# A change to a kernel

A Trainium2 kernel in raw Bass. Each change is traced through the code before it is run; then its result is given, and at the end why.

## The inputs

From the reference program:

~~~python
D_MODEL = 1024
BATCH = 1
SEQ = 256
DEPTH = 2
N_META = 16
Q_BLOCK = 128
ROPE_THETA = 500000.0
RMS_EPS = 1e-6
MLA_HEADS = 8
MLA_NOPE = 64
MLA_ROPE = 32
MLA_V = 64
MLA_Q_RANK = 384
MLA_KV_RANK = 256
DIFF_HEADS = 4
DIFF_DH = 64
DIFF_ROPE = DIFF_DH // 4
D_FF = -(-(8 * D_MODEL) // (3 * 256)) * 256
COL_Q_LAT = MLA_Q_RANK
COL_KV_LAT = MLA_KV_RANK
COL_K_ROPE = MLA_ROPE
COL_DIFF_Q = DIFF_HEADS * 2 * DIFF_DH
COL_DIFF_K = DIFF_HEADS * 2 * DIFF_DH
COL_DIFF_V = DIFF_HEADS * 2 * DIFF_DH
COL_GATE_A = D_MODEL
COL_GATE_B = D_MODEL
IN_COLS = COL_Q_LAT + COL_KV_LAT + COL_K_ROPE + COL_DIFF_Q + COL_DIFF_K + COL_DIFF_V + COL_GATE_A + COL_GATE_B
kernel_name = "hybrid_mla_diffattn_gated_block"
_drawn_inputs = setup_inputs
def setup_inputs(seed: int = 0) -> dict:
    key = jax.random.key(seed)
    ks = jax.random.split(key, 20)
    f32 = jnp.float32
    def w(k, shape, fan_in):
        return jax.random.normal(k, shape, f32) * (fan_in ** -0.5)
    def gain(k, shape):
        return 1.0 + 0.02 * jax.random.normal(k, shape, f32)
    return {
        "x": jax.random.normal(ks[0], (BATCH, SEQ, D_MODEL), f32),
        "meta_tokens": jax.random.normal(ks[1], (N_META, D_MODEL), f32),
        "norm_mix_pre": gain(ks[2], (DEPTH, D_MODEL)),
        "norm_mix_post": gain(ks[3], (DEPTH, D_MODEL)),
        "norm_ffn_pre": gain(ks[4], (DEPTH, D_MODEL)),
        "norm_ffn_post": gain(ks[5], (DEPTH, D_MODEL)),
        "w_in": w(ks[6], (DEPTH, D_MODEL, IN_COLS), D_MODEL),
        "mla_q_norm": gain(ks[7], (DEPTH, MLA_Q_RANK)),
        "mla_kv_norm": gain(ks[8], (DEPTH, MLA_KV_RANK)),
        "mla_w_uq": w(ks[9], (DEPTH, MLA_Q_RANK, MLA_HEADS * (MLA_NOPE + MLA_ROPE)), MLA_Q_RANK),
        "mla_w_ukv": w(ks[10], (DEPTH, MLA_KV_RANK, MLA_HEADS * (MLA_NOPE + MLA_V)), MLA_KV_RANK),
        "w_o_mla": w(ks[11], (DEPTH, MLA_HEADS * MLA_V, D_MODEL), MLA_HEADS * MLA_V),
        "diff_lambda": 0.1 * jax.random.normal(ks[12], (DEPTH, 4, DIFF_DH), f32),
        "diff_subln": gain(ks[13], (DEPTH, 2 * DIFF_DH)),
        "w_o_diff": w(ks[14], (DEPTH, DIFF_HEADS * 2 * DIFF_DH, D_MODEL), DIFF_HEADS * 2 * DIFF_DH),
        "w_out": w(ks[15], (DEPTH, D_MODEL, D_MODEL), D_MODEL),
        "w_gate_up": w(ks[16], (DEPTH, D_MODEL, 2 * D_FF), D_MODEL),
        "w_down": w(ks[17], (DEPTH, D_FF, D_MODEL), D_FF),
    }
def setup_inputs(seed=0):
    import zlib
    import numpy as np
    out = dict(_drawn_inputs(seed))
    spreads = {}
    factors = {'norm_ffn_post': 3.379,
     'mla_q_norm': 8.0,
     'mla_kv_norm': 7.302,
     'diff_lambda': 8.0,
     'diff_subln': 7.788}
    for name, (base, spread) in spreads.items():
        noise = np.random.default_rng([zlib.crc32(name.encode()), seed]).standard_normal(out[name].shape)
        drawn = base * np.exp(spread * noise) if base else spread * noise
        out[name] = __import__('jax').numpy.asarray(drawn.astype(out[name].dtype))
    for name, factor in factors.items():
        out[name] = (out[name] * factor).astype(out[name].dtype)
    return out
~~~

## The kernel

This version passes the check below. Parts that the changes do not touch are left out, as marked.

~~~python
import concourse.bass as bass
from concourse import mybir
from contextlib import ExitStack
import math
import numpy as np
P = 128
D_MODEL, SEQ, DEPTH, N_META = 1024, 256, 2, 16
TOK = SEQ + N_META
MLA_HEADS, NOPE, ROPE, MLA_V = 8, 64, 32, 64
Q_RANK, KV_RANK = 384, 256
DIFF_HEADS, DIFF_DH = 4, 64
DIFF_ROPE = DIFF_DH // 4
# ... lines 13 to 15 left out
DIFF_SCALE = 1.0 / math.sqrt(DIFF_DH)
LAM_INIT = [0.8 - 0.6 * math.exp(-0.3 * l) for l in range(DEPTH)]
MASKED = -1e30
# ... lines 19 to 31 left out
B0, B1, A0, A1 = 0, 272, 272, 416
# ... lines 33 to 36 left out
UNITS = DIFF_HEADS + MLA_HEADS
MAPS = 2 * DIFF_HEADS + MLA_HEADS
PRODUCTS = DIFF_HEADS + MLA_HEADS // 2
def first_map(u):
    return 2 * u if u < DIFF_HEADS else u + DIFF_HEADS
MOVED = range(DIFF_HEADS, UNITS - 2)
SENDS = 4
FETCHES = 2
def moved_to(l, u):
    return len(MOVED) * l + u - MOVED[0] + 1
def pair_moved_to(l, u):
    return len(MOVED) // 2 * l + (u - MOVED[0]) // 2 + 1
def turned_to(l, u):
    return (UNITS - len(MOVED)) * l + (u if u < MOVED[0] else u - len(MOVED)) + 1
# ... lines 51 to 58 left out
PE_ADDS = {POST_MIX, POST_FFN, NORMS + POST_MIX, NORMS + POST_FFN}
LAST_NORM = NORMS * DEPTH - 1
CHUNKS = {PRE_MIX: KC, NQ: QC, NKV: KVC, POST_MIX: KC, PRE_FFN: KC, POST_FFN: KC}
# ... lines 62 to 69 left out
G_MIXPRE, G_MIXPOST, G_FFNPRE, G_FFNPOST, G_Q, G_KV, G_SUB = 0, 8, 16, 24, 32, 35, 37
# ... lines 71 to 81 left out
class Plan:
    def __init__(self):
# ... lines 84 to 105 left out
        self.bank, self.before = [], []
        last = {}
# ... lines 108 to 120 left out
        for l in range(DEPTH):
            for k in range(NORMS):
                if k in CHUNKS and (l or k != PRE_MIX):
                    K = l * NORMS + k
                    self.sq0[K], self.add0[K] = s, a
                    for c in range(1, CHUNKS[k]):
                        last = c == CHUNKS[k] - 1 and K in PE_ADDS
# ... lines 128 to 130 left out
                        users.append(("sum", K) if last else ("add", a))
                    s += CHUNKS[k]
def build_trunk(nc: bass.Bass, xT, x_rows, first_weights, weights, lam_in, consts, gain_rows, out):
    f32, f32r, bf16 = mybir.dt.float32, mybir.dt.float32r, mybir.dt.bfloat16
    ALU, ACT, AX = mybir.AluOpType, mybir.ActivationFunctionType, mybir.AxisListType
    plan = Plan()
    ctx = ExitStack()
    with ctx:
# ... lines 139 to 146 left out
        (w_raw, w_hi, w_lo, x_sb, hh, hl, y, rstd_h, rstd_q, acc, sq, rc_d, rs_d, rc_q, rs_q,
         cst, identb, maskb, small, pm_room, tres), at = place(base, [
# ... lines 149 to 151 left out
            ("rstd_h", [P, TOK], f32), ("rstd_q", [P, TOK], f32), ("acc", [P, 2, TOK], f32), ("sq", [P, 2, TOK], f32),
            ("rcos_d", [P, TOK], f32), ("rsin_d", [P, TOK], f32), ("rcos_q", [P, TOK], f32),
            ("rsin_q", [P, TOK], f32),
            ("cst", [P, C_ALL - 512 + 128], f32), ("identb", [P, P], bf16), ("maskb", [P, P], bf16),
            ("small", [P, 80], f32), ("pm_room", [P, 2, TOK], f32),
            ("tres", [P, TOK], f32)])
        (head_rstd,), _ = place(base + 4 * ((RAW + 2 * RING) * SLOT + GAIN_COLS + 4 * KC * TOK + 6 * TOK), [("head_rstd", [P, DIFF_HEADS * TOK], f32)])
        (e_second,), _ = place(base + 4 * ((RAW + 2 * RING) * SLOT + GAIN_COLS + 4 * KC * TOK + 2 * TOK), [("e_second", [P, 2, A1], f32)])
        assert _ <= base + 4 * ((RAW + 2 * RING) * SLOT + GAIN_COLS + 4 * KC * TOK + 6 * TOK)
        key_rotary_slots = [plan.slot[l, "lat", 5] for l in range(DEPTH)]
        kr_low, kr_sum = pm_room[0:ROPE, 0, :], pm_room[64:96, 1, :]
        lat_tmp_at = at - 4 * 3 * TOK
# ... lines 164 to 169 stand in the diff
            ("v_tok", [P, 3, 1024], f32), ("gates", [P, 16, TOK], f32)])
        gates_last_at = at - 4 * TOK
        k_t = nc.alloc_sbuf_tensor_at("k_t", [P, MLA_HEADS, TOK], f32, offset=base + 4 * ((RAW + 2 * RING) * SLOT + GAIN_COLS + 3 * KC * TOK))
        lat_at = at
        (lat_hi, lat_lo), at = place(lat_at, [("lat_hi", [P, QC + KVC, TOK], f32r), ("lat_lo", [P, QC + KVC, TOK], f32r)])
        (e_t, pt, ptm), _ = place(lat_at, [("e_t", [P, 2, E_COLS], f32), ("pt", [P, 2, N_META + PT_COLS], f32), ("ptm", [P, UNITS, 16], f32)])
        assert _ <= at
        v_at = at
        (kv_t, dv_t), at = place(v_at, [("kv_t", [P, MLA_HEADS, TOK], f32), ("dv_t", [P, DIFF_HEADS, TOK], f32)])
        (am_hi, am_lo, od), _ = place(v_at, [("am_hi", [P, 4, TOK], f32r), ("am_lo", [P, 4, TOK], f32r),
                                             ("od", [P, DIFF_HEADS, TOK], f32)])
        assert _ <= at
        (b_t,), at = place(at, [("b_t", [P, 4, TOK], f32)])
        (pt_a,), _ = place(base + 4 * ((RAW + 2 * RING) * SLOT + GAIN_COLS + 4 * KC * TOK + 6 * TOK), [("pt_a", [P, 2, N_META + PT_COLS], f32)])
        (pt_b0,), _ = place(lat_at + 4 * (2 * E_COLS + 2 * (N_META + PT_COLS) + 16 * UNITS), [("pt_b0", [P, N_META + PT_COLS], f32)])
        assert _ <= lat_at + 4 * 10 * TOK
        (pt_b1,), _ = place(lat_tmp_at + 4 * TOK, [("pt_b1", [P, N_META + PT_COLS], f32)])
        moved = nc.dram_tensor("moved", (DEPTH * len(MOVED) * A1, P), f32).ap()
        (pm,), _ = place(lat_tmp_at, [("pm", [16, 3, 256], f32)])
        (maskmb,), _ = place(gates_last_at, [("maskmb", [16, 256], bf16)])
# ... lines 190 to 192 left out
        (w_first,), _ = place(att0, [("w_first", [P, FIRST * SLOT], f32)])
        (x_tok, x_sq), _ = place(att0 + 4 * 16 * TOK, [("x_tok", [P, 3, D_MODEL], f32), ("x_sq", [P, 3, D_MODEL], f32)])
        dqk_at = att0 + 4 * MLA_HEADS * TOK
        (od_hi, od_lo), _ = place(dqk_at, [("od_hi", [P, 4, TOK], f32r), ("od_lo", [P, 4, TOK], f32r)])
        (ff_hi, ff_lo, gbuf, ubuf, sbuf_, pbuf), _ = place(att0, [
            ("ff_hi", [P, FC, TOK], f32r), ("ff_lo", [P, FC, TOK], f32r), ("gbuf", [P, 2, TOK], f32),
            ("ubuf", [P, 2, TOK], f32), ("sbuf", [P, 2, TOK], f32), ("pbuf", [P, 2, TOK], f32)])
        (gain_bc, r_tok), _ = place(_, [("gain_bc", [P, D_MODEL], f32), ("r_tok", [P, 2, D_MODEL], f32)])
        assert _ <= nc.sbuf_usable_end
        (o_tok, o_sq), _ = place(base + 4 * ((RAW + 2 * RING) * SLOT + GAIN_COLS + KC * TOK), [("o_tok", [P, 2, D_MODEL], f32), ("o_sq", [P, 2, D_MODEL], f32)])
        assert _ <= base + 4 * ((RAW + 2 * RING) * SLOT + GAIN_COLS + 3 * KC * TOK)
# ... lines 204 to 216 left out
        mx = [small[:, 56 + 4 * i:60 + 4 * i] for i in range(2)]
        sm = [small[:, 64 + 4 * i:68 + 4 * i] for i in range(2)]
# ... lines 219 to 223 left out
        pscale, nscale = small[:, 32:35], small[:, 36:38]
# ... lines 225 to 231 left out
        ps = [ctx.enter_context(nc.psum_tensor(f"bank{i}", [P, 512], f32)) for i in range(8)]
        def sem(name):
            return ctx.enter_context(nc.semaphore(name))
        piece_in = [sem(f"piece_in{q}") for q in range(len(PIECES))]
        rows_in, row_squared = sem("rows_in"), sem("row_squared")
        piece_hi, piece_lo = sem("piece_hi"), sem("piece_lo")
        raw_in = [sem(f"raw_in{i}") for i in range(RAW)]
        x_in = [sem(f"x_in{q}") for q in range(5)]
        id_in, tables_in, mask_in, lam_loaded, out_done = (sem(n) for n in ("id_in", "tables_in", "mask_in", "lam_loaded", "out_done"))
        hi_ready, lo_ready = sem("hi_ready"), sem("lo_ready")
        pe_done, tile_free, act_free = sem("pe_done"), sem("tile_free"), sem("act_free")
        dve_step = sem("dve_step")
        warm_ready, const_ready, lam_ready, lam_exp = sem("warm_ready"), sem("const_ready"), sem("lam_ready"), sem("lam_exp")
        sq_ready, sq_added = sem("sq_ready"), sem("sq_added")
        norm_sum, norm_std, norm_rec, norm_bc, norm_ready = (sem(n) for n in ("norm_sum", "norm_std", "norm_rec", "norm_bc", "norm_ready"))
        r_ready, h_hi, h_lo = sem("r_ready"), sem("h_hi_ready"), sem("h_lo_ready")
        lat_ready_hi = sem("lat_hi_ready")
        rope_in, rope_done, kr_ready, kr_copied = sem("rope_in"), sem("rope_done"), sem("kr_ready"), sem("kr_copied")
        k_copied, q_placed = sem("k_copied"), sem("q_placed")
        v_ready, v_copied = sem("v_ready"), sem("v_copied")
        v_padded, probs_padded = sem("v_padded"), sem("probs_padded")
# ... lines 253 to 258 stand in the diff
        pt_ready, pt_copied, pv_ready, out_hi, out_copied = (sem(n) for n in ("pt_ready", "pt_copied", "pv_ready", "out_hi", "out_copied"))
        eps_ready = sem("eps_ready")
        od_summed = sem("od_summed")
        od_squared, od_ready, od_hi_ready, od_lo_ready = sem("od_squared"), sem("od_ready"), sem("od_hi_ready"), sem("od_lo_ready")
        sig_ready, mix_ready, mix_hi, mix_lo = sem("sig_ready"), sem("mix_ready"), sem("mix_hi"), sem("mix_lo")
        gain_rows_in, r_turned, r_tok_ready = sem("gain_rows_in"), sem("r_turned"), sem("r_tok_ready")
        r_sent = sem("r_sent")
        o_done, o_summed, o_biased, o_rooted, o_scaled, o_inverse, o_ready = (
            sem(n) for n in ("o_done", "o_summed", "o_biased", "o_rooted", "o_scaled", "o_inverse", "o_ready"))
        silu_done, ff_prod, ff_hi_ready, ff_lo_ready = sem("silu_done"), sem("ff_prod"), sem("ff_hi_ready"), sem("ff_lo_ready")
# ... lines 269 to 274 left out
        def bank_of(t):
            return plan.bank[t]
# ... lines 277 to 280 left out
            return DIFF_HEADS * (TOK - T0(l)) // 32
        def maps_of(u):
            if u < DIFF_HEADS:
                return [(4, e_t[:, u % 2, :], 0), (5, e_second[:, u % 2, :], 2)]
            return [(4 + u % 2, e_t[:, u % 2, :], 0)]
# ... lines 286 to 292 stand in the diff
            return 0 if l < DEPTH - 1 else N_META
        def boundary_from(b):
            return N_META if b >= 2 * DEPTH - 1 else 0
        @block.sync
        def _(sp):
# ... lines 298 to 303 left out
            for i, (a, b) in enumerate(PIECES):
# ... lines 305 to 322 left out
            for l in range(DEPTH):
                d0 = plan.slot[l, "down", 0]
                end = d0 if l < DEPTH - 1 else plan.slots
                def send_probs(u):
                    sp.wait_ge(probs_turned, moved_to(l, u))
# ... lines 328 to 330 left out
                def fetch_probs(u):
# ... lines 332 to 335 left out
                    if moved_to(l, u) > 1:
                        sp.wait_ge(probs_landed, 16 * FETCHES * (moved_to(l, u) - 1))
                    sp.wait_ge(probs_sent[u % 2], 16 * SENDS * pair_moved_to(l, u))
                    p, rows = probs_of(u), moved_rows(l, u)
                    sp.dma_start(p[:, N_META + T_B0:].rearrange("p (c q) -> p c q", c=2)[:, :, 0:P], rows[B0:B0 + 2 * P, :].rearrange("(c k) q -> k c q", c=2)).then_inc(probs_landed, 16)
                    sp.dma_start(p[:, N_META + T_A0:N_META + T_A0 + P], rows[A0:A0 + P, :]).then_inc(probs_landed, 16)
# ... lines 342 to 375 left out
        def _(act):
# ... lines 377 to 388 left out
            def square(K, c, src, t0):
# ... lines 390 to 393 left out
                else:
                    if plan.sq_free[K, c]:
                        how, value = plan.sq_free[K, c]
                        act.wait_ge(sq_added if how == "add" else norm_sum, value)
# ... lines 398 to 407 left out
            def latent_eps(K):
                act.wait_ge(norm_std, K + 1)
                act.activation(eps_h, std[K % 2][:, 0:len(CH)], ACT.Square, scale=math.sqrt(EPS)).then_inc(eps_ready, 1)
            def latent(l, i):
# ... lines 412 to 414 left out
                if l and i == 0:
                    act.wait_ge(pt_ready, turned_to(0, UNITS - 1))
                    act.wait_ge(probs_landed, 16 * FETCHES * moved_to(0, MOVED[-1]))
                square(K, i if i < QC else i - QC, ps[bank_of(t)][:, c0:TOK], c0)
                act.activation(lat_hi[:, i, c0:], ps[bank_of(t)][:, c0:TOK], ACT.Copy,
                               scale=gain[:, l, G_Q + i:G_Q + i + 1]).then_inc(lat_ready_hi, 1)
            def root(K, bank, width, t0, heads=1, col=0):
# ... lines 422 to 425 left out
                act.activation(std[K % 2][:, 0:n], ps[bank][:, col:col + n], ACT.Sqrt, bias=eps, scale=1.0 / width).then_inc(norm_std, 1)
            def boundary(b, K, g, l):
                t0 = boundary_from(b)
                for c in range(KC):
                    act.wait_ge(r_ready, KC * (b - 1) + c + 1)
                    act.activation(hh[:, c, t0:], r[:, c, t0:], ACT.Copy, scale=gain[:, l, g + c:g + c + 1]).then_inc(h_hi, 1)
# ... lines 432 to 437 left out
            def first_hi(*chunks):
                for c in chunks:
                    act.wait_ge(x_in[X_OF[c]], 16)
                    act.activation(hh[:, c, :], r[:, c, :], ACT.Copy, scale=gain[:, 0, G_MIXPRE + c:G_MIXPRE + c + 1]).then_inc(h_hi, 1)
# ... lines 442 to 467 left out
            for c in (1, 0):
                n = CH[c][1] - CH[c][0]
                act.activation(x_sq[0:n, c, :], x_tok[0:n, c, :], ACT.Square, accum_out=x_sum[0:n, c:c + 1]).then_inc(row_squared, 1)
            split(FIRST + 3)
            act.wait_ge(row_squared, len(CH))
            act.activation(std[0][:, 0:len(CH)], x_sum, ACT.Sqrt, bias=eps, scale=1.0 / D_MODEL).then_inc(norm_std, 1)
            latent_eps(PRE_MIX)
            latent(0, 4)
            for l in range(DEPTH):
# ... lines 477 to 495 left out
                act.activation(k_t[64:96, :, :], krope[64:96, None, :].to_broadcast([32, MLA_HEADS, TOK]), ACT.Copy).then_inc(kr_ready, 1)
# ... lines 497 to 510 left out
                def v_evac(g):
                    act.wait_ge(v_ready, 3 * l + g + 1)
                    if g == 0:
                        act.wait_ge(v_padded, l + 1)
                    for c, (a, b) in enumerate(KEYS):
                        n = b - a
                        if g == 0:
                            act.activation(v_tok[0:n, c, 0:512], ps[4 + c][0:n, :], ACT.Copy).then_inc(v_copied, 1)
# ... lines 519 to 532 stand in the diff
                        return
                    act.wait_ge(pv_ready, PRODUCTS * l + products_to(u))
                    if u < DIFF_HEADS:
                        act.activation(od[:, u, t0:], ps[7][:, t0:TOK], ACT.Copy).then_inc(out_copied, 1)
                        return
                    act.activation(am_hi[:, (u - DIFF_HEADS) // 2, t0:], ps[7][:, t0:TOK], ACT.Copy).then_inc(out_hi, 1)
                def fetch_edges(u):
                    if u == MOVED[0]:
                        act.wait_ge(edges_padded, l + 1)
                    if u >= MOVED[0] + 4:
                        act.wait_ge(pv_ready, PRODUCTS * l + products_to(u - 4))
                    if moved_to(l, u) > 1:
                        act.wait_ge(edges_landed, 16 * 2 * (moved_to(l, u) - 1))
                    act.wait_ge(probs_sent[u % 2], 16 * SENDS * pair_moved_to(l, u))
                    for at, row in ((T_A1, A0 + P), (T_B2, B0 + 2 * P)):
                        act.dma_start(probs_of(u)[0:16, N_META + at:N_META + at + 16], moved_rows(l, u)[row:row + 16, P - 16:]).then_inc(edges_landed, 16)
                def pt_evac(u):
                    if u in MOVED:
                        return
                    act.wait_ge(pt_ready, turned_to(l, u))
                    b = u % 2
                    act.activation(pt[:, b, N_META:], ps[6][:, 0:PT_COLS], ACT.Copy).then_inc(pt_copied, 1)
                for i in range(16):
                    u = i - 4
                    if u < 0:
                        split(S("gate") + i + HI_AHEAD)
                        if i < 3:
# ... lines 560 to 564 left out
                            if i == 1 and l == 0:
                                act.wait_ge(lam_ready, 1)
                                act.activation(lam_e, lamp, ACT.Exp).then_inc(lam_exp, 1)
                        elif l == 0:
                            act.wait_ge(meta_shift, 1)
                            act.activation(pm[:, 1, 0:128], pm[:, 0, 0:128], ACT.Exp, scale=pscale[0:16, 2:3])
                            act.activation(pm[:, 1, 128:256], pm[:, 0, 128:256], ACT.Exp, scale=DIFF_SCALE).then_inc(meta_exp, 1)
# ... lines 572 to 575 left out
                    if 2 <= u < DIFF_HEADS + 2:
                        hi_out(u - 2)
                    elif u - 4 in MOVED:
                        hi_out(u - 4)
                    split(S("gate") + i + HI_AHEAD)
                    if u - 2 in MOVED:
                        fetch_edges(u - 2)
                    if u == 0 and l == 0:
                        act.wait_ge(meta_pt, 1)
                        act.wait_ge(probs_padded, 1)
                        act.activation(ptm[0:16, :, :], ps[7][0:16, 256:256 + 16 * UNITS].rearrange("p (a b) -> p a b", a=UNITS), ACT.Copy).then_inc(meta_copied, 1)
                    if u == UNITS - 1:
                        act.activation(idle_act, eps, ACT.Sqrt)
                    if u == 5:
# ... lines 590 to 600 stand in the diff
                    emptied(act, TL("gate") + 4 * q + 3)
                    act.activation(gates[:, 4 * q:4 * q + 4, t0:], gates[:, 4 * q:4 * q + 4, t0:], ACT.Sigmoid).then_inc(sig_ready, 1)
                def heads_hi(a, b):
                    for d in range(a, b):
                        act.wait_ge(od_ready, DIFF_HEADS * l + d + 1)
                        act.activation(od_hi[:, d, t0:], od[:, d, t0:], ACT.Copy, scale=gsub[:, l:l + 1]).then_inc(od_hi_ready, 1)
# ... lines 607 to 686 left out
            for c in range(2):
                for n in range(2):
                    act.wait_ge(o_done, 2 * c + n + 1)
                    act.activation(o_sq[:, c, n * HALF:(n + 1) * HALF], ps[4 + 2 * c + n][:, :], ACT.Square,
                                   accum_out=o_sum[:, 2 * c + n:2 * c + n + 1]).then_inc(o_summed, 1)
                act.wait_ge(o_summed, 2 * c + 2)
                act.wait_ge(o_biased, c + 1)
                act.activation(o_std[:, c:c + 1], o_sum[:, 2 * c + 1:2 * c + 2], ACT.Sqrt, bias=o_bias[:, c:c + 1], scale=1.0 / D_MODEL).then_inc(o_rooted, 1)
        @block.gpsimd
        def _(pool):
            def sum_squares(K, t0):
                for c in range(1, CHUNKS[K % NORMS] - (K in PE_ADDS)):
# ... lines 699 to 701 left out
                    pool.tensor_tensor(acc[:, K % 2, t0:], acc[:, K % 2, t0:], sq[:, plan.sq_place[K, c], t0:], ALU.add).then_inc(sq_added, 1)
            def rope_add(l, i, dst, src):
# ... lines 704 to 708 left out
                pool.tensor_tensor(dst, dst, src, ALU.add).then_inc(rope_done, 1)
            def constants_cast():
# ... lines 711 to 713 left out
                pool.tensor_copy(identb[:, :], ident)
                pool.tensor_copy(maskb[:, :], stage[:, 0, 0:P])
                pool.tensor_copy(maskmb[:, 0:128], stage[0:16, 0, 128:256])
                pool.tensor_copy(maskmb[:, 128:256], stage[0:16, 1, 0:128]).then_inc(const_ready, 1)
            for l in range(DEPTH):
                t0, K0 = T0(l), NORMS * l
                sum_squares(K0 + NQ, t0)
                sum_squares(K0 + NKV, 0)
                if l == 0:
                    constants_cast()
# ... lines 724 to 729 stand in the diff
                pool.wait_ge(pe_done, plan.tile_done[plan.tile[l, "ukv", MLA_HEADS - 1]])
                rope_add(l, 2, dqk[:, 4:8, :], rot["dk"])
                rope_add(l, 3, q_rot[:, :, t0:], rot["uq"][:, :, t0:])
                pool.wait_ge(rope_done, 4 * (l + 1))
                if l == 0:
                    pool.memset(ptm[:, :, :], 0.0)
                pool.memset(e_t[:, :, A1:E_COLS], 0.0).then_inc(probs_padded, 1)
                if l == 0:
# ... lines 738 to 744 stand in the diff
                    for u in range(UNITS):
                        if u - (2 if u not in MOVED else 4) in (0, 1, 4, 5):
                            pool.wait_ge(pv_ready, products_to(u - (2 if u not in MOVED else 4)))
                        if u >= UNITS - 2:
                            pool.wait_ge(pv_ready, DIFF_HEADS)
                        pool.tensor_copy(probs_of(u)[:, 0:N_META], ptm[:, u, :]).then_inc(meta_placed, 1)
                pool.wait_ge(norm_bc, K0 + NDIFF + 1)
                for d in range(DIFF_HEADS):
                    w = TOK - t0
                    pool.tensor_tensor(od[:, d, t0:], head_rstd[:, d * w:(d + 1) * w], od[:, d, t0:], ALU.mult).then_inc(od_ready, 1)
                for m in range(KC):
                    emptied(pool, plan.tile[l, "ob", m])
                    pool.tensor_tensor(gates[:, 8 + m, t0:], gates[:, 8 + m, t0:], gates[:, m, t0:], ALU.add).then_inc(mix_ready, 1)
                sum_squares(K0 + POST_MIX, t0)
                sum_squares(K0 + PRE_FFN, t0)
                def product(j, i=None):
# ... lines 761 to 767 left out
                    pool.tensor_tensor(pbuf[:, j % 2, t0:], sbuf_[:, j % 2, t0:], ubuf[:, j % 2, t0:], ALU.mult).then_inc(ff_prod, 1)
# ... lines 769 to 777 left out
        def _(dve):
            steps = [0]
            def step(ins):
                steps[0] += 1
                ins.then_inc(dve_step, 1)
                return steps[0]
            def after(v):
                dve.wait_ge(dve_step, v)
# ... lines 786 to 802 left out
            def take(K, bank, dst, t0):
                dve.wait_ge(norm_bc, K + 1)
                dve.tensor_copy(dst[:, t0:], ps[bank][:, 64 + t0:64 + TOK]).then_inc(norm_ready, 1)
            def evac(t, dst, factor, rows=slice(0, P), t0=0):
                dve.wait_ge(pe_done, plan.tile_done[t])
                dve.tensor_tensor(dst, ps[bank_of(t)][rows, t0:TOK], factor, ALU.mult).then_inc(tile_free, 1)
            def lo_part(b, c, g, l, t0):
                dve.wait_ge(h_hi, KC * b + c + 1)
                dve.scalar_tensor_tensor(out=hl[:, c, t0:], in0=r[:, c, t0:], scalar=gain[:, l, g + c:g + c + 1],
                                         in1=hh[:, c, t0:].bitcast(f32), op0=ALU.mult, op1=ALU.subtract).then_inc(h_lo, 1)
            def residual(b, K, gp, lp, t0):
                parts, made = (tres, rstd_q), {}
                def product(c):
                    if c >= 2:
                        dve.wait_ge(r_ready, KC * (b - 1) + c - 1)
                    ins = dve.scalar_tensor_tensor(out=parts[c % 2][:, t0:], in0=y[:, c, t0:], scalar=gain[:, lp, gp + c:gp + c + 1],
# ... lines 819 to 823 left out
                def add(c):
# ... lines 825 to 828 left out
                    dve.tensor_tensor(r[:, c, t0:], r[:, c, t0:], parts[c % 2][:, t0:], ALU.add).then_inc(r_ready, 1)
# ... lines 830 to 844 left out
            dve.memset(identb[:, :], 0.0).then_inc(warm_ready, 1)
            def piece_split(i):
# ... lines 847 to 851 left out
                ins = dve.tensor_tensor(w_lo[:, 0:FIRST, a * P:b * P], piece_of(w_first, a, b), w_hi[:, 0:FIRST, a * P:b * P].bitcast(f32), ALU.subtract)
# ... lines 853 to 864 left out
            def latent_lo(l, i):
# ... lines 866 to 868 left out
                dve.scalar_tensor_tensor(out=lat_lo[:, i, c0:], in0=ps[bank_of(t)][:, c0:TOK], scalar=gain[:, l, G_Q + i:G_Q + i + 1],
                                         in1=lat_hi[:, i, c0:].bitcast(f32), op0=ALU.mult, op1=ALU.subtract).then_inc(tile_free, 1)
# ... lines 871 to 874 left out
            dve.reduce_sum(x_sum[:, 2:3], x_sq[:, 2, :], AX.X).then_inc(row_squared, 1)
# ... lines 876 to 880 left out
            def lambda_sums():
# ... lines 882 to 886 left out
                dve.reduce_sum(lamp, prod, AX.X).then_inc(lam_ready, 1)
# ... lines 888 to 896 left out
            for l in range(DEPTH):
# ... lines 898 to 922 left out
                dve.tensor_tensor(kr_sum, ps[bank_of(t)][0:ROPE, 0:TOK], kr_low, ALU.add).then_inc(tile_free, 1)
# ... lines 924 to 928 left out
                def query_scales(K, n):
# ... lines 930 to 936 left out
                    dve.tensor_scalar(nscale, pscale[:, 0:2], -1.0, None, ALU.mult).then_inc(norm_ready, 1)
                for st, base_c in (("dq", 0), ("dk", 4)):
# ... lines 939 to 959 left out
                    after(v)
# ... lines 961 to 963 left out
                for st, i in TURNS:
                    if st != "ukv":
                        split(S(st, i) + AHEAD)
                    if st == "dv":
                        evac(TL("dv", i), dv_t[:, i, :], rstd_h[:, :])
                        if i == 0:
                            after(products)
                            emptied(dve, TL("uq", 1))
                            dve.stream_shuffle(rot["uq"][:, :, t0:], rot["uq"][:, :, t0:], swap_m).then_inc(rope_in, 1)
                    elif st == "ukv":
# ... lines 974 to 977 left out
                    elif i == 0:
                        for j in range(2):
                            t = TL("uq", j)
                            dve.wait_ge(pe_done, plan.tile_done[t])
                            products = step(dve.tensor_tensor(rot["uq"][:, j, t0:], ps[bank_of(t)][:, t0:TOK], sin_m[:, t0:], ALU.mult))
                            evac(t, q_rot[:, j, t0:], cos_m[:, t0:], t0=t0)
                def gate(i):
# ... lines 985 to 1001 stand in the diff
                    e = maps_of(u)[0][1]
                    dve.wait_ge(exp_ready, M + 1)
                    v = step(dve.reciprocal(s[:, 0:2], s[:, 0:2]))
                    after(v)
                    v = step(dve.tensor_scalar(e[:, B0:B1], e[:, B0:B1], s[:, 0:1], None, ALU.mult))
                    ins = dve.tensor_scalar(e[:, A0:A1], e[:, A0:A1], s[:, 1:2], None, ALU.mult)
                    if u >= DIFF_HEADS:
                        ins.then_inc(probs_ready, 1)
                        if u in MOVED:
                            after(v)
                            dve.wait_ge(probs_ready, UNITS * l + u + 1)
                            if u - 2 in MOVED:
                                dve.wait_ge(probs_sent[u % 2], 16 * SENDS * pair_moved_to(l, u - 2))
                            dve.transpose(e_second[:, u % 2, :], e[:, 0:A1]).then_inc(probs_turned, 1)
                        return
                    step(ins)
                    dve.wait_ge(exp_ready, M + 2)
                    v = step(dve.reciprocal(s[:, 2:4], s[:, 2:4]))
                    after(v)
                    v = step(dve.tensor_scalar(s[:, 2:4], s[:, 2:4], neglam[:, l:l + 1], None, ALU.mult))
                    after(v)
                    for part, (a, b), done in ((1, (A0, A1), probs_first), (0, (B0, B1), probs_ready)):
                        dve.scalar_tensor_tensor(out=e[:, a:b], in0=e_second[:, u % 2, a:b], scalar=s[:, 2 + part:3 + part],
                                                 in1=e[:, a:b], op0=ALU.mult, op1=ALU.add).then_inc(done, 1)
# ... lines 1026 to 1031 left out
                for i in range(16):
                    u = i - 4
                    if u < 0:
# ... lines 1035 to 1039 left out
                        if i == 3 and l == 0:
# ... lines 1041 to 1055 left out
                            dve.tensor_tensor(pm[:, 2, 128:192], pm[:, 2, 128:192], pm[:, 2, 192:256], ALU.add).then_inc(meta_probs, 1)
# ... lines 1057 to 1067 left out
                    if u == 6:
                        n = head_blocks(l)
                        dve.wait_ge(od_squared, l + 1)
                        dve.tensor_reduce(head_part[:, 0:n], od_sq[:, 0:32 * n].rearrange("p (b j) -> p b j", j=32), AX.X, ALU.add, apply_transpose=True).then_inc(od_summed, 1)
# ... lines 1072 to 1077 left out
                dve.transpose(head_rstd[:, 0:32 * n].rearrange("p (b j) -> p b j", j=32), head_rec[:, 0:n, None].to_broadcast([P, n, 32])).then_inc(norm_bc, 1)
# ... lines 1079 to 1081 left out
                for m in range(KC):
# ... lines 1083 to 1085 left out
                    if m in (4, 5):
                        for d in (2 * m - 8, 2 * m - 7):
                            dve.wait_ge(od_hi_ready, DIFF_HEADS * l + d + 1)
                            dve.scalar_tensor_tensor(out=od_lo[:, d, t0:], in0=od[:, d, t0:], scalar=gsub[:, l:l + 1],
                                                     in1=od_hi[:, d, t0:].bitcast(f32), op0=ALU.mult, op1=ALU.subtract).then_inc(od_lo_ready, 1)
# ... lines 1091 to 1122 left out
                def pair(j, i=None, first=False):
# ... lines 1124 to 1129 left out
                    for k, buf in ((0, gbuf), (1, ubuf)):
# ... lines 1131 to 1133 left out
                        dve.tensor_tensor(buf[:, j % 2, t0:], ps[bank_of(t + k + (0 if i is None else RING))][:, t0:TOK], rstd_h[:, t0:], ALU.mult).then_inc(tile_free, 1)
# ... lines 1135 to 1167 left out
            for c in range(2):
                halves = [slice(n * HALF, (n + 1) * HALF) for n in range(2)]
                for n, cols in enumerate(halves):
                    dve.wait_ge(o_summed, 2 * c + n + 1)
                    if n == 0:
                        dve.tensor_scalar(o_bias[:, c:c + 1], o_sum[:, 2 * c:2 * c + 1], 1.0 / D_MODEL, EPS, ALU.mult, ALU.add).then_inc(o_biased, 1)
                    dve.tensor_tensor(o_tok[:, c, cols], ps[4 + 2 * c + n][:, :], gain_bc[:, cols], ALU.mult).then_inc(o_scaled, 1)
# ... lines 1175 to 1178 left out
                for cols in halves:
                    dve.scalar_tensor_tensor(out=o_tok[:, c, cols], in0=o_tok[:, c, cols], scalar=o_rec[:, c:c + 1], in1=r_tok[:, c, cols],
                                             op0=ALU.mult, op1=ALU.add).then_inc(o_ready, 1)
        @block.tensor
        def _(pe):
# ... lines 1184 to 1262 left out
            def sums(a, bank, col, srcs, count=True, last_ready=None):
                chunks = token_chunks(a)
                for s, src in enumerate(srcs):
                    if s:
                        last_ready()
                    for c, (t_a, _) in enumerate(chunks):
                        last = s == len(srcs) - 1 and c == len(chunks) - 1
# ... lines 1270 to 1272 left out
            def norm_sums(K, bank, t0):
# ... lines 1274 to 1279 left out
                sums(t0, bank, 0, parts, last_ready=lambda: pe.wait_ge(sq_ready, plan.sq0[K] + CHUNKS[k]))
# ... lines 1281 to 1298 left out
            for l in range(DEPTH):
# ... lines 1300 to 1368 left out
                def meta_rows():
                    pe.matmul(ps[7][0:16, 0:256], identb[0:16, 0:16], maskmb[:, :], start=True, stop=False)
                    maps = [(q, k) for u_ in range(4, 12) for q, k in qk(u_, 0, 16)]
                    maps += [qk(u_, 0, 16)[s] for s in range(2) for u_ in range(4)]
                    for m, (q, k) in enumerate(maps):
# ... lines 1374 to 1378 left out
                def meta_transposes():
                    pe.wait_ge(meta_probs, 1)
                    for u in range(UNITS):
                        m = 8 + u if u < DIFF_HEADS else u - DIFF_HEADS
                        mm = pe.matmul(ps[7][0:16, 256 + 16 * u:272 + 16 * u], pm[:, 2, 16 * m:16 * m + 16], ident[0:16, 0:16],
                                       start=True, stop=True)
                    mm.then_inc(meta_pt, 1)
# ... lines 1386 to 1400 stand in the diff
                    pe.matmul(ps[6][:, HEAD_SUMS:HEAD_SUMS + n], same_place, head_part[:, 0:n], start=True, stop=True).then_inc(norm_sum, 1)
                def first_scores():
                    pe.wait_ge(v_copied, 9 * (l + 1))
                    scores(0)
                def transposes(u):
                    if u < DIFF_HEADS:
                        pe.wait_ge(probs_first, DIFF_HEADS * l + u + 1)
                    else:
                        pe.wait_ge(probs_ready, UNITS * l + u + 1)
                    if u == 0:
                        pe.wait_ge(probs_padded, l + 1)
                    else:
                        pe.wait_ge(pt_copied, turned_to(l, u) - 1)
                    e = maps_of(u)[0][1]
                    for end, src in ((T_A1 + 16, A0 + P), (T_A0 + P, A0), (T_B2 + 16, B0 + 2 * P), (T_B0 + P, B0), (T_B1 + P, B0 + P)):
                        if u < DIFF_HEADS and end == T_B2 + 16:
                            pe.wait_ge(probs_ready, UNITS * l + u + 1)
                        mm = pe.transpose(ps[6][:, end - P:end], e[:, src:src + P], ident)
                    mm.then_inc(pt_ready, 1)
                def pv(u):
                    if u in MOVED:
                        pe.wait_ge(probs_landed, 16 * FETCHES * moved_to(l, u))
                        pe.wait_ge(edges_landed, 16 * 2 * moved_to(l, u))
                    else:
                        pe.wait_ge(pt_copied, turned_to(l, u))
# ... lines 1426 to 1547 left out
            def part(k, c, n):
# ... lines 1549 to 1609 left out
        S = lambda name, i=0: plan.slot[l, name, i]
# ... lines 1611 to 1643 left out
def kernel(x, meta_tokens, norm_mix_pre, norm_mix_post, norm_ffn_pre, norm_ffn_post, w_in, mla_q_norm,
# ... lines 1645 to 1667 left out
    ins = [nc.dram_tensor(k, v.shape, f32, kind="ExternalInput").ap() for k, v in arrays.items()]
# ... lines 1669 to 1672 left out
~~~

## The check

Each version is built for the chip and then run in the instruction-level simulator with its race detector on. The run must end, and the outputs must be finite and agree with the reference within bounds. A version can fail by a data race, a semaphore race, a deadlock, NaN or inf, wrong values, a read of memory that it has not written, or a refusal by the build. The simulator fills memory that was never written with NaN and refuses most reads of bytes that still belong to an earlier tile. The race detector takes semaphore waits and drains, with what follows from them, as order. Queue order serves between TensorE's matmuls and transposes, except in the row-tile case below; on another engine it does not order a compute instruction's write after an earlier compute instruction's read, whatever the distance. It also counts as data races, when nothing orders them, two engines on one PSUM bank and 32-partition quadrant, reads included; two matmuls from different row tiles of one tiling mode into one bank and quadrant; and two Pool instructions in which different Q7 cores both read or both write the same 16 partitions, the cores being counted from each operand's start partition. A wait on an engine's compute instruction covers its earlier compute instructions. Most reads of SBUF or PSUM bytes last written under another tensor's name are refused, padding included.

## Change 1, to the kernel above

~~~diff
--- before.py
+++ after.py
@@ -164,6 +164,7 @@
         r = x_sb[:, GAIN_COLS:].rearrange("p (k t) -> p k t", k=KC)
         gain = x_sb[:, 0:DEPTH * GAINS].rearrange("p (l g) -> p l g", l=DEPTH)
         rstd_kv = tres
+        mask = rstd_q
         att0 = at
         (q_t, dqk, v_tok, gates), at = place(att0, [
             ("q_t", [P, MLA_HEADS, TOK], f32), ("dqk_t", [P, 8, TOK], f32),
@@ -253,6 +254,7 @@
         meta_half, meta_scores, meta_shift, meta_exp = (sem(n) for n in ("meta_half", "meta_scores", "meta_shift", "meta_exp"))
         meta_probs, meta_pt, meta_copied, meta_placed = sem("meta_probs"), sem("meta_pt"), sem("meta_copied"), sem("meta_placed")
         probs_first = sem("probs_first")
+        mask_ready = sem("mask_ready")
         probs_turned, probs_landed, edges_landed, edges_padded = (sem(n) for n in ("probs_turned", "probs_landed", "edges_landed", "edges_padded"))
         probs_sent = [sem(f"probs_sent{i}") for i in range(2)]
         scores_ready, negmax_ready, exp_ready, probs_ready = (sem(n) for n in ("scores_ready", "negmax_ready", "exp_ready", "probs_ready"))
@@ -286,7 +288,7 @@
         def probs_of(u):
             if u not in MOVED:
                 return pt[:, u % 2, :]
-            return pt_a[:, u % 2, :] if (u - MOVED[0]) // 2 % 2 == 0 else (pt_b0, pt_b1)[u % 2][:, :]
+            return pt_a[:, u % 2, :] if (u - MOVED[0]) // 2 == 1 else (pt_b0, pt_b1)[u % 2][:, :]
         def moved_rows(l, u):
             return moved[(moved_to(l, u) - 1) * A1:moved_to(l, u) * A1, :]
         def T0(l):
@@ -519,14 +521,11 @@
                         else:
                             act.activation(v_tok[0:n, c, 512 + 256 * (g - 1):768 + 256 * (g - 1)], ps[4 + c][0:n, 0:256], ACT.Copy).then_inc(v_copied, 1)
                 def exps(u):
-                    if u - 2 in MOVED:
-                        act.wait_ge(probs_turned, moved_to(l, u - 2))
-                    for m, (bank, e, s) in enumerate(maps_of(u)):
+                    for m, (_, e, s) in enumerate(maps_of(u)):
                         act.wait_ge(negmax_ready, MAPS * l + first_map(u) + m + 1)
                         for part, (a, b) in enumerate(((B0, B1), (A0, A1))):
-                            scale = DIFF_SCALE if u < DIFF_HEADS else pscale[:, part:part + 1]
-                            last = act.activation(e[:, a:b], ps[bank][:, a:b], ACT.Exp, bias=mx[u % 2][:, s + part:s + part + 1],
-                                                  scale=scale, accum_out=sm[u % 2][:, s + part:s + part + 1])
+                            last = act.activation(e[:, a:b], e[:, a:b], ACT.Exp, bias=mx[u % 2][:, s + part:s + part + 1],
+                                                  scale=-1.0, accum_out=sm[u % 2][:, s + part:s + part + 1])
                         last.then_inc(exp_ready, 1)
                 def hi_out(u):
                     if not ends_product(u):
@@ -590,11 +589,11 @@
                         act.wait_ge(out_copied, PRODUCTS * l + DIFF_HEADS)
                         w = TOK - t0
                         act.activation(od_sq[:, 0:DIFF_HEADS * w].rearrange("p (a b) -> p a b", a=DIFF_HEADS), od[:, :, t0:], ACT.Square).then_inc(od_squared, 1)
-                hi_out(MOVED[-1])
                 pt_evac(UNITS - 1)
                 act.wait_ge(norm_sum, K0 + NDIFF)
                 n = head_blocks(l)
                 act.activation(head_std[:, 0:n], ps[6][:, HEAD_SUMS:HEAD_SUMS + n], ACT.Sqrt, bias=eps, scale=1.0 / (2 * DIFF_DH)).then_inc(norm_std, 1)
+                hi_out(MOVED[-1])
                 split(S("oa") + HI_AHEAD)
                 hi_out(UNITS - 1)
                 def sigmoids(q):
@@ -724,6 +723,8 @@
                     pool.wait_ge(const_ready, 2)
                 rope_add(l, 0, krope[64:96, :], b_t[64:96, 0, :])
                 pool.wait_ge(rope_done, 4 * l + 1)
+                pool.memset(mask[:, 0:TOK - P], 0.0)
+                pool.tensor_copy(mask[:, TOK - P:], maskb[:, :]).then_inc(mask_ready, 1)
                 pool.memset(v_tok[:, 2, :], 0.0).then_inc(v_padded, 1)
                 pool.wait_ge(v_padded, l + 1)
                 rope_add(l, 1, dqk[:, 0:4, t0:], rot["dq"][:, :, t0:])
@@ -738,7 +739,7 @@
                     pool.wait_ge(meta_copied, 1)
                 else:
                     emptied(pool, plan.tile[l, "ukv", MLA_HEADS - 1])
-                for p in (probs_of(MOVED[0]), probs_of(MOVED[1]), pt_b0, pt_b1):
+                for p in (pt_a[:, 0, :], pt_a[:, 1, :], pt_b0, pt_b1):
                     ins = pool.memset(p[:, N_META + T_A1:].rearrange("p (c q) -> p c q", q=16)[:, ::(T_B2 - T_A1) // 16, :], 0.0)
                 ins.then_inc(edges_padded, 1)
                 if l == 0:
@@ -985,17 +986,19 @@
                     evac(TL("gate") + i, gates[:, i, t0:], rstd_h[:, t0:], t0=t0)
                 def negmax(u):
                     U = UNITS * l + u
-                    if U >= 2:
-                        dve.wait_ge(probs_ready, U - 1)
-                    for m, (bank, _, s) in enumerate(maps_of(u)):
+                    if u - 2 in MOVED:
+                        dve.wait_ge(probs_turned, moved_to(l, u - 2))
+                    elif U >= 2:
+                        dve.wait_ge(pt_ready, turned_to(l, u - 2) if u >= 2 else turned_to(l - 1, u - 2 + UNITS))
+                    if u == 0:
+                        dve.wait_ge(mask_ready, l + 1)
+                    for m, (bank, e, s) in enumerate(maps_of(u)):
                         dve.wait_ge(scores_ready, MAPS * l + first_map(u) + m + 1)
-                        dve.reduce_max(mx[u % 2][:, s:s + 1], ps[bank][:, B0:B1], AX.X)
-                        v = step(dve.reduce_max(mx[u % 2][:, s + 1:s + 2], ps[bank][:, A0:A1], AX.X))
-                        after(v)
-                        if u < DIFF_HEADS:
-                            dve.tensor_scalar(mx[u % 2][:, s:s + 2], mx[u % 2][:, s:s + 2], -DIFF_SCALE, None, ALU.mult).then_inc(negmax_ready, 1)
-                        else:
-                            dve.tensor_tensor(mx[u % 2][:, s:s + 2], mx[u % 2][:, s:s + 2], nscale, ALU.mult).then_inc(negmax_ready, 1)
+                        for part, (a, b) in enumerate(((B0, B1), (A0, A1))):
+                            last = dve.tensor_tensor_reduce(out=e[:, a:b], in0=ps[bank][:, a:b], in1=mask[:, TOK - b + a:],
+                                                            scale=-DIFF_SCALE if u < DIFF_HEADS else nscale[:, part:part + 1], scalar=-MASKED,
+                                                            op0=ALU.add, op1=ALU.min, accum_out=mx[u % 2][:, s + part:s + part + 1])
+                        last.then_inc(negmax_ready, 1)
                 def probs(u):
                     M = MAPS * l + first_map(u)
                     s = sm[u % 2]
@@ -1386,15 +1389,12 @@
                 def scores(u):
                     U = UNITS * l + u
                     if U:
-                        pe.wait_ge(exp_ready, MAPS * l + first_map(u))
+                        pe.wait_ge(negmax_ready, MAPS * l + first_map(u))
                     banks = (ps[4], ps[5]) if u < DIFF_HEADS else (ps[4 + u % 2],)
                     for bank, (q_b, k) in zip(banks, qk(u, 144, 272)):
                         pe.matmul(bank[:, B0:B1], q_b, k, start=True, stop=False)
                     for bank, (q_a, k) in zip(banks, qk(u, 16, 144)):
-                        pe.matmul(bank[:, A0:A1], q_a, k[:, 0:144], start=False, stop=False)
-                    for bank in banks:
-                        diagonals = bank[:, 144:432].rearrange("p (a b) -> p a b", a=2)[:, :, 0:P]
-                        pe.matmul(diagonals, identb[:, :], maskb[:, None, :].to_broadcast([P, 2, P]), start=False, stop=True).then_inc(scores_ready, 1)
+                        pe.matmul(bank[:, A0:A1], q_a, k[:, 0:144], start=False, stop=True).then_inc(scores_ready, 1)
                 def head_sums():
                     n = head_blocks(l)
                     pe.wait_ge(od_summed, l + 1)
~~~

### Trace

1. The diff in order:
 - `mask = rstd_q`, a second handle on the [P, 272] f32 tensor.
 - New semaphore `mask_ready`.
 - `probs_of`: units 4,5,8,9 now use pt_b0/pt_b1; units 6,7 use pt_a.
 - `exps`: in place on e_t/e_second, scale -1.0, `probs_turned` wait removed.
 - `hi_out(MOVED[-1])` moves behind the head root.
 - Pool fills `mask` (144 zeros, then maskb).
 - The edge memset names pt_a directly.
 - `negmax`: DVE tensor_tensor_reduce from banks 4/5 into e and mx, with new waits on `pt_ready`/`probs_turned`.
 - `scores`: waits `negmax_ready`, and the diagonal mask matmul is gone.

2. Mask geometry. Part B has (a,b)=(0,272), so the slice is `mask[:, 0:]`: 272 columns, zeros at 0..143 and maskb at 144..271. Its queries are tokens 144..271, so the diagonal falls on keys 144..271. Part A has (272,416), so the slice is `mask[:, 128:]`: 144 columns, 16 zeros and then maskb, meeting keys 16..143 for queries 16..143. The removed matmul put maskb at bank columns 144..271 and 288..415, the same places. An identity stationary gave maskb untransposed, so orientation agrees.

3. Arithmetic. With out = (score + mask) * -scale, e holds the negated scaled score. The min from seed 1e30 gives -max, and the exponential is exp(-e + mx), which is exp(scaled score - max). A masked differential element becomes 1.25e29 and its exponential is 0. MLA maps take `nscale[:, part:part+1]`, the negated pscale with part 0 for B, as the old multiplication paired them. Every row has unmasked keys, so the seed does not win.

4. Operands. in0 is PSUM and in1 is SBUF, so only one tensor input comes from PSUM, as the Trainium skill's PSUM page demands. Output and accumulator are f32 in SBUF. The scale is an immediate or a [P,1] operand. Whether the builder takes a pointer in `scale` is not decided by any printed line; that remains a small risk.

5. Who writes `mask` first? Pool writes both column ranges under rstd_q's own tensor. maskb is cast by Pool, and layer 0 passes `const_ready` 2 beforehand. `mask_ready` l+1 is awaited at u=0 and covers the earlier memset. The two writes cover disjoint columns 0..143 and 144..271.

6. Is rstd_q still live when Pool overwrites it? Its printed use is `parts = (tres, rstd_q)` in `residual`. For layer 1 that is layer 0's FFN residual on DVE, finished before the rope inputs that Pool waits for. The consumers of the query norm are `pscale/nscale`, per-row scales made in `query_scales`. The lines making the rotary query tables are left out; the printed lines show no reader of rstd_q after Pool's write except `negmax`. At the far end, POST_MIX's residual overwrites it on DVE after probs(11) waited for `exp_ready`, itself behind negmax(11). That order is carried by semaphores.

7. Does DVE overwrite e_t under a reader? For u=2, layer 0, it waits `pt_ready` turned_to(0,0)=1, after the PE transposes of unit 0. For u=5: turned_to(0,3)=4. For u=6: `probs_turned` moved_to(0,4)=1. For u=11: moved_to(0,9)=6. For layer 1, u=0 and 1: turned_to(0,10)=5 and turned_to(0,11)=6. Each names the previous user of the parity slot. It also implies `exp_ready` of u-2, so mx is free. The removed ACT wait follows from `negmax_ready`.

8. e_second. Units 0..3 write it in negmax. For u=2,3 the reader probs(u-2) completes before `pt_ready`. At layer 1, u=0, the last readers were the sends of units 8 and 9. Their `probs_sent` leads to the fetches, `probs_landed`, pv, and the rest of layer 0 before DVE reaches this point. Below it lie acc and sq: 832 of 1088 words. The latent norms' sums come before `norm_bc`, which DVE awaits. The e_t area held lat_hi/lat_lo, whose PE readers precede DVE's evacuations.

9. PSUM. ACT no longer reads banks 4/5. For u=5, scores waits for `negmax_ready` 9, all maps of units 0..4, so bank 5's former reader is done. B uses start=True and clears the bank's bits. A uses start=False on columns 272..415 with clear bits, hence overwrites. Increments are 2 per differential unit and 1 per MLA unit, totalling MAPS=16, matching the waits.

10. Can the new DVE wait close a cycle? negmax(u) needs transposes(u-2). Formerly exps(u) had to be ordered after that same PE read of e_t, so PE already issued transposes(u-2) ahead of work needing exps(u). The ACT evacuation of the preceding turned unit also comes earlier. PE's loop is not printed, so a gate tile ahead of those transposes whose bank is emptied behind negmax(u) cannot be excluded, but nothing printed shows one.

11. Slot exchange. Units 8,9 reuse the slots of 4,5 as before, so `u >= MOVED[0] + 4` and Pool's `u-4 in (4,5)` still name the right predecessor. All four buffers get padded edges. pt_b1 overlaps pm and tres: Pool waits `meta_copied` in layer 0, and the DMAs wait `probs_turned`, behind DVE's reads of tres. pt_b0's last reader is now pv(8). latent(1,0) comes after hi_out(9) on ACT, which waited for `pv_ready`.

12. The moved hi_out(9). head_rstd lies over pt_a, whose last readers are now pv(6) and pv(7). At u=11 ACT has executed hi_out(7), before the root, so head_rstd is written later than those reads. The exchange thus supports the move. Does PE need out_hi of units 8/9 before head_sums or transposes(11)? The calls are in left-out lines. A product of units 10/11 needs `pt_copied` of unit 11 before it finishes, and a cycle would require it to start before head_sums; this is unshown.

13. Weighing: no printed access is left unordered and the values agree. The riskiest new access is DVE's write of e in negmax, closed by `dve.wait_ge(pt_ready, turned_to(...))` and the `probs_turned` branch. Remaining doubt is the unprinted PE order around head_sums and any hidden rstd_q reader. The forecast is a pass.

Verdict before the run: it passes the check (chance of passing: 72 in 100).

### Result

The version passed the check. It also gave the right result on a Trainium2 chip.

## Why change 1 passed

A near version failed with a data race:

~~~text
RaceCondition: Single-core race (core 0)
WRITE(head_rstd_70) without proper synchronization with prior op READ(pt_a_88) which is PE instruction #1129, but this WRITE is only synchronized with PE instructions through #1116.
Prior Instruction I-5775 :  PE Matmult wait:S[meta_placed]>=10 out=[dt.float32@bank7_set:[[512, 64], [1, 272]]] in=[dt.float32@pt_a_88_set:[[864, 128], [1, 272]], dt.float32@v_tok_74_set+768:[[3072, 128], [1, 64]]] start_tensor_calc=True stop_tensor_calc=False tile_size=(128, 64) tile_position=(0, 0) 
[cut]
~~~

From that version to this one:

~~~diff
--- before.py
+++ after.py
@@ -289,5 +289,5 @@
             if u not in MOVED:
                 return pt[:, u % 2, :]
-            return pt_a[:, u % 2, :] if (u - MOVED[0]) // 2 % 2 == 0 else (pt_b0, pt_b1)[u % 2][:, :]
+            return pt_a[:, u % 2, :] if (u - MOVED[0]) // 2 == 1 else (pt_b0, pt_b1)[u % 2][:, :]
         def moved_rows(l, u):
             return moved[(moved_to(l, u) - 1) * A1:moved_to(l, u) * A1, :]
@@ -740,5 +740,5 @@
                 else:
                     emptied(pool, plan.tile[l, "ukv", MLA_HEADS - 1])
-                for p in (probs_of(MOVED[0]), probs_of(MOVED[1]), pt_b0, pt_b1):
+                for p in (pt_a[:, 0, :], pt_a[:, 1, :], pt_b0, pt_b1):
                     ins = pool.memset(p[:, N_META + T_A1:].rearrange("p (c q) -> p c q", q=16)[:, ::(T_B2 - T_A1) // 16, :], 0.0)
                 ins.then_inc(edges_padded, 1)
~~~

The place most likely to break is the memory that `head_rstd` shares with `pt_a`. Both are placed at the same base expression, and `dve.transpose(head_rstd[:, 0:32 * n]...)` overwrites it after the attention units of each layer.

In the near version `(u - MOVED[0]) // 2 % 2 == 0` gives `pt_a` to units 4, 5, 8 and 9. The PV matmuls of units 8 and 9 then still read `pt_a` close to that write. The message shows it: WRITE(head_rstd_70) against READ(pt_a_88) by PE instruction #1129, with the write ordered only through #1116. The `bank7` output and the `v_tok` operand make it a PV product. The `pt_a` operand has no offset, so it is slot 0, which only units 4 and 8 use in the near version. The wait `meta_placed` >= 10 and the cover that `hi_out(7)` gives unit 4 leave unit 8.

In this version `(u - MOVED[0]) // 2 == 1` gives `pt_a` to units 6 and 7 only. ACT runs `hi_out(u - 4)` in the gate loop, so `hi_out(7)` at u = 11 waits on `pv_ready` for that pair before the head root. The root feeds the chain to the `head_rstd` write.

The change moves `hi_out(MOVED[-1])`, the wait for units 8 and 9, behind the root. With the exchanged slots that wait no longer has to guard `pt_a`. The deciding rule is the checker's, applied in the message: a write needs proper synchronization, by semaphore waits or drains and what follows from them, with another engine's earlier read of overlapping bytes.

The trace in hindsight. The forecast was right. Step 12 decided it: it names the overlap, the last `pt_a` readers pv(6) and pv(7), and `hi_out(7)` before the root.

Step 8's "832 of 1088 words" is right: `e_second` takes 2 × 416 = 832 words of the 4·272 = 1088 words of `acc` and `sq`.

Step 9 is false in "ACT no longer reads banks 4/5". Only `exps` stopped reading them: `v_evac` still copies out of `ps[4 + c]`, and the final `o_sq` activations read `ps[4 + 2 * c + n]`. The scores are kept apart from `v_evac` by `pe.wait_ge(v_copied, 9 * (l + 1))` in `first_scores`, so the forecast did not suffer.

Steps 4, 6, 10 and 12 rested partly on what the printed lines do not show: the pointer `scale`, hidden `rstd_q` readers, and PE order in the gate loop and around `head_sums`. The pass settles these for the build and the simulator; the chip run gave the right result.

To carry over. When a wait is moved behind the start of a chain that overwrites aliased memory, list which loop units still use the alias under the buffer-selection rule, and check that the waits left before the chain cover the last of them.
